# A change to a kernel

A Trainium2 kernel in Tile. Each change is traced through the code before it is run; then its result is given, and at the end why.

## The inputs

From the reference program:

~~~python
D_MODEL = 1024
BATCH = 1
SEQ = 1024
DEPTH = 1
RWKV_WIDTH = D_MODEL // 2
RWKV_HEAD = 64
RWKV_HEADS = RWKV_WIDTH // RWKV_HEAD
DECAY_RANK = 64
AAA_RANK = 64
GATE_RANK = 128
RWKV_SPLITS = (RWKV_WIDTH, 2 * RWKV_WIDTH, 3 * RWKV_WIDTH,
               3 * RWKV_WIDTH + DECAY_RANK, 3 * RWKV_WIDTH + DECAY_RANK + AAA_RANK)
N_RWKV_COLS = 3 * RWKV_WIDTH + DECAY_RANK + AAA_RANK + GATE_RANK
LNX_EPS = 64e-5
S5_WIDTH = D_MODEL // 2
S5_GROUP = 16
S5_GROUPS = S5_WIDTH // S5_GROUP
S5_STATE = 64
STEP_MIN = 1e-3
STEP_MAX = 1e-1
N_IN_COLS = N_RWKV_COLS + S5_WIDTH + 2 * D_MODEL
D_FF = 256 * ((8 * D_MODEL // 3 + 255) // 256)
CONV_WIDTH = 3
NORM_EPS = 1e-6
kernel_name = 'hybrid_rwkv7_s5_gated_merge_convffn'
~~~

The reference program's inputs, by name, type and shape:

~~~text
x: float32 [1, 1024, 1024]
norm_mix_pre: float32 [1, 1024]
norm_mix_post: float32 [1, 1024]
norm_ffn_pre: float32 [1, 1024]
norm_ffn_post: float32 [1, 1024]
w_in: float32 [1, 1024, 4352]
b_gate: float32 [1, 2048]
rwkv_shift_mu: float32 [1, 1792]
rwkv_w0: float32 [1, 512]
rwkv_w2: float32 [1, 64, 512]
rwkv_a0: float32 [1, 512]
rwkv_a2: float32 [1, 64, 512]
rwkv_g2: float32 [1, 128, 512]
rwkv_k_k: float32 [1, 512]
rwkv_k_a: float32 [1, 512]
rwkv_r_k: float32 [1, 8, 64]
rwkv_lnx_w: float32 [1, 512]
rwkv_lnx_b: float32 [1, 512]
s5_a_re: float32 [1, 32, 64]
s5_a_im: float32 [1, 32, 64]
s5_b_re: float32 [1, 32, 64, 16]
s5_b_im: float32 [1, 32, 64, 16]
s5_c_re: float32 [1, 32, 16, 64]
s5_c_im: float32 [1, 32, 16, 64]
s5_d: float32 [1, 512]
s5_log_step: float32 [1, 32]
s5_w_glu: float32 [1, 512, 512]
s5_b_glu: float32 [1, 512]
w_branch_rwkv: float32 [1, 512, 1024]
w_branch_s5: float32 [1, 512, 1024]
w_out: float32 [1, 1024, 1024]
ffn_w_up: float32 [1, 1024, 5632]
ffn_conv_w: float32 [1, 3, 5632]
ffn_conv_b: float32 [1, 5632]
ffn_w_down: float32 [1, 2816, 1024]
~~~

## The kernel

This version passes the check below. Parts that the changes do not touch are left out, as marked.

~~~python
import math
from contextlib import ExitStack
import numpy as np
import concourse.bass as bass
import concourse.tile as tile
from concourse import mybir
F32 = mybir.dt.float32
F32R = mybir.dt.float32r
I32 = mybir.dt.int32
AF = mybir.ActivationFunctionType
ALU = mybir.AluOpType
AX = mybir.AxisListType
# ... lines 13 to 21 left out
HALF = (slice(0, 64), slice(64, 128))
# ... lines 23 to 27 left out
for _n, _c in (("g_mix_pre", 8), ("g_mix_post", 8), ("g_ffn_pre", 8), ("g_ffn_post", 8),
               ("b_gate", 16), ("mu", 14), ("w0", 4), ("a0", 4), ("k_k", 4), ("k_a", 4),
               ("r_k", 4), ("lnx_w", 4), ("lnx_b", 4), ("b_glu", 4),
               ("cw0", 44), ("cw1", 44), ("cw2", 44), ("cb", 44)):
# ... lines 32 to 36 left out
for _n, _c in (("ident", 128), ("gmask", 128), ("ones_bd", 128), ("nrow", 128),
# ... lines 38 to 41 left out
def _constants():
# ... lines 43 to 51 left out
    put("nrow", np.broadcast_to(p[None, :], (128, 128)))
    put("smask", np.broadcast_to((np.arange(512) % 64 != 0)[None, :], (128, 512)))
    return c
class Kern:
# ... lines 56 to 63 left out
    def nm(self, s):
        self.n += 1
        return f"{s}_{self.n}"
    def t4(self, shape):
        return self.s5p.tile(list(shape), F32, tag="T4", name=self.nm("t4"), bufs=NT4)
# ... lines 69 to 91 left out
    def cst(self, name):
        o, n = CST[name]
        return self.csts[:, o:o + n]
    def rsqrt(self, x, n, tag):
        nc = self.nc
        V = nc.vector
# ... lines 98 to 110 left out
    def load_w(self, *srcs, pool=None):
# ... lines 112 to 114 left out
        with self.tc.high_priority(HPW):
            for src in srcs:
                for o in range(0, src.shape[1], 512):
# ... lines 118 to 123 left out
                    nc.scalar.copy(h[:, :n], f[:, :n])
                    nc.vector.tensor_tensor(l[:, :n], f[:, :n], h[:, :n].bitcast(F32), ALU.subtract)
# ... lines 126 to 128 left out
    def mm3_steps(self, ps, w, wk, xh, xl):
        wh, wl = w
        n = len(xh)
        for k in range(n):
            j = wk + k
            self.open += (k == 0) - (k == n - 1)
            o = slice(j % 4 * 128, j % 4 * 128 + 128)
# ... lines 136 to 144 left out
    def drive(self, lanes):
        lanes = [[prio, gen, 0.0] for prio, gen in lanes]
        while lanes:
            for lane in lanes:
                prio, gen, ready = lane
                if self.fill and not self.pause and self.credit < 0:
                    continue
                if ready() if callable(ready) else ready <= self.now:
                    with self.tc.high_priority(prio):
                        r = next(gen, None)
                    if r is None:
                        lanes.remove(lane)
                    else:
                        self.now += r[0]
                        self.credit -= PACE * r[0] * (r[2] if len(r) > 2 else 1)
                        lane[2] = r[1] if callable(r[1]) else self.now + r[1]
                    break
            else:
                if not self.background():
                    t = [x[2] for x in lanes if not callable(x[2])]
                    assert t, "no lane can run"
                    self.now = min(t)
# ... lines 167 to 179 left out
    def split(self, hi, lo, x, eng=None):
        self.nc.scalar.copy(hi, x)
        (eng or self.nc.vector).tensor_tensor(lo, x, hi.bitcast(F32), ALU.subtract)
    def split_half(self, hi, lo, x, eng=None):
        self.nc.scalar.mul(hi, x, 0.5)
        self.nc.vector.scalar_tensor_tensor(lo, x, 0.5, hi.bitcast(F32), ALU.mult, ALU.subtract)
# ... lines 186 to 204 left out
    def rstd(self, ss, eps, scale):
        v = self.small.tile([128, 4], F32, tag="rv", name=self.nm("rv"), bufs=2)
        self.nc.vector.tensor_scalar(v, ss[:, :4], scale, eps, ALU.mult, ALU.add)
        return self.rsqrt(v, 4, "nr")
    def spread(self, bc, y):
        for tb in range(4):
            self.nc.tensor.transpose(bc[:, tb * 128:(tb + 1) * 128], y[:, tb:tb + 1].to_broadcast([128, 128]),
                                     self.cst("ident"))
    def setup(self):
# ... lines 214 to 216 left out
        nc.gpsimd.dma_start(self.csts[:, 0:128], self.a["cst"][:, 0:128])
        nc.gpsimd.dma_start(self.vecs, self.a["vec"])
        nc.gpsimd.dma_start(self.csts[:, 128:NCST], self.a["cst"][:, 128:NCST])
# ... lines 220 to 239 left out
    def s5_setup(self):
        nc, V = self.nc, self.nc.vector
# ... lines 242 to 244 left out
        with self.tc.tile_pool(name="s5tmp", bufs=1) as pool:
# ... lines 246 to 269 left out
            def exp_parts(x):
# ... lines 271 to 278 left out
                k2 = tt(k, k1, ALU.subtract)
# ... lines 280 to 303 left out
            rho = tt(rho1, t_, ALU.subtract)
            e = tt(rho1, rho, ALU.subtract)
            e = tt(e, t_, ALU.subtract)
            rlo = stt(n, -C3, e, ALU.mult, ALU.add)
            rr = tt(rho, rlo, ALU.add)
            PI_ = 3.1415925
            def sincos(x):
# ... lines 311 to 314 left out
                nc.scalar.activation(co, ab, AF.Sin, bias=self.hpi, scale=-1.0)
# ... lines 316 to 332 left out
            qi = tt(tt(u1, u2, ALU.subtract), rd, ALU.mult)
            m = rnd(rho, 8.0 / TWO_PI)
            p8 = ts(rho, 8.0, None, ALU.mult)
# ... lines 336 to 341 left out
            s["fh"] = c.tile([128, 32], F32, name="s5fh")
            s["fl"] = c.tile([128, 32], F32, name="s5fl")
            y = ts(f, 1.5 * 2.0 ** 11, None, ALU.add)
            ts(y, -1.5 * 2.0 ** 11, None, ALU.add, out=s["fh"])
            V.tensor_tensor(s["fl"], f, s["fh"], ALU.subtract)
# ... lines 347 to 350 left out
            wi = tt(u1, u2, ALU.subtract)
            def halves(top, bot, name):
                y = c.tile([128, 32], F32, name=name)
                for (x, sg), sl in ((top, slice(0, 64)), (bot, slice(64, 128))):
# ... lines 355 to 358 left out
            s["w3"] = halves((wr, 1), (wi, 1), "s5w3")
            s["w4"] = halves((wi, -1), (wr, 1), "s5w4")
            r2 = tt(r, r, ALU.mult)
            r4 = tt(r2, r2, ALU.mult)
            s["rho"] = c.tile([128, 32], F32, name="s5rho")
            V.tensor_tensor(s["rho"], r4, r4, ALU.mult)
# ... lines 365 to 370 left out
            for w in (1, 2, 4):
                br = ar[:, w:w + 1, :].to_broadcast([128, w, 32])
                bi = ai[:, w:w + 1, :].to_broadcast([128, w, 32])
                xr_, xi_ = ar[:, 1:w + 1, :], ai[:, 1:w + 1, :]
                t1 = pool.tile([128, w, 32], F32, name=self.nm("pw"))
                t2 = pool.tile([128, w, 32], F32, name=self.nm("pw"))
                V.tensor_tensor(t1, xr_, br, ALU.mult)
                V.tensor_tensor(t2, xi_, bi, ALU.mult)
                V.tensor_tensor(ar[:, w + 1:2 * w + 1, :], t1, t2, ALU.subtract)
                t1 = pool.tile([128, w, 32], F32, name=self.nm("pw"))
                t2 = pool.tile([128, w, 32], F32, name=self.nm("pw"))
                V.tensor_tensor(t1, xr_, bi, ALU.mult)
                V.tensor_tensor(t2, xi_, br, ALU.mult)
                V.tensor_tensor(ai[:, w + 1:2 * w + 1, :], t1, t2, ALU.add)
            s["ar"], s["ai"] = ar, ai
            q1 = c.tile([128, 9, 32], F32, name="s5q1")
            q2 = c.tile([128, 9, 32], F32, name="s5q2")
            V.tensor_copy(q1[0:64], ar[0:64])
            V.tensor_scalar(q1[64:128], ai[64:128], -1.0, None, ALU.mult)
            V.tensor_scalar(q2[0:64], ai[0:64], -1.0, None, ALU.mult)
            V.tensor_scalar(q2[64:128], ar[64:128], -1.0, None, ALU.mult)
            s["q1"], s["q2"] = q1, q2
            s["d"] = c.tile([16, 32], F32, name="s5d")
            nc.sync.dma_start(s["d"], a["s5_d"])
    def s5_load(self, b):
        g8 = slice(b * 8, b * 8 + 8)
        self.s5w[b] = []
        for n, j in (("s5_b", 0), ("s5_b", 1), ("s5_c", 0), ("s5_c", 1)):
            t = self.s5c.tile([128, 8, 16], F32, tag=f"{n}{j}", name=self.nm(n), bufs=2)
            self.nc.sync.dma_start(t, self.a[n][j, :, g8, :])
            self.s5w[b].append(t)
    def s5_tables(self, b, d):
        nc, V, G, A = self.nc, self.nc.vector, self.nc.gpsimd, self.nc.scalar
        s, a = self.s5, self.a
        g8 = slice(b * 8, b * 8 + 8)
        mm = nc.tensor.matmul
        def bc_c(x):
            return x[:, g8].unsqueeze(2).to_broadcast([128, 8, 16])
        bre, bim, cre, cim = self.s5w[b]
        def small():
            return self.s5p.tile([128, 8, 16], F32, tag="sml", bufs=6, name=self.nm("sml"))
        def lin(out, x, p, y, q, op, eng):
            t1, t2 = small(), small()
            eng.tensor_tensor(t1, x, p, ALU.mult)
            eng.tensor_tensor(t2, y, q, ALU.mult)
            eng.tensor_tensor(out, t1, t2, op)
# ... lines 417 to 423 stand in the diff
            V.tensor_tensor(t.rearrange("p g j c -> p j g c"), x.unsqueeze(1).to_broadcast([128, 8, 8, 16]),
                            p[:, 0:8, g8].unsqueeze(3).to_broadcast([128, 8, 8, 16]), ALU.mult)
        V.tensor_tensor(w, w, wt, ALU.add)
        ca = self.s5p.tile([128, 8, 9, 16], F32, tag="ca", name=self.nm("ca"), bufs=2)
        ct = self.s5p.tile([128, 8, 9, 16], F32, tag="ct", name=self.nm("ct"))
        cb = self.s5p.tile([128, 8, 9, 16], F32, tag="cb", name=self.nm("cb"), bufs=2)
        def tab(eng, t, x, q, j0):
            eng.tensor_tensor(t[:, :, j0:9, :].rearrange("p g j c -> p j g c"), x.unsqueeze(1).to_broadcast([128, 9 - j0, 8, 16]),
                              q[:, j0:9, g8].unsqueeze(3).to_broadcast([128, 9 - j0, 8, 16]), ALU.mult)
# ... lines 433 to 442 stand in the diff
        for g in range(8):
            nc.tensor.transpose(ps[:, g], w[:, g], self.cst("ident"))
        A.copy(wT[:, :, 0:2, :], ps.rearrange("p g (a n) -> p g a n", n=64))
        A.mul(wT[:, :, 2, :], ps[:, :, 0:64], -1.0)
        yield 1.0, 0
        kpad = self.s5p.tile([16, 8, 15, 16], F32, tag="kpad", name=self.nm("kpad"))
        G.memset(kpad[:, :, 0:7, :], 0.0)
        ps = self.chk().rearrange("p (g n) -> p g n", n=128)
        for g in range(8):
            mm(ps[0:16, g], bb[:, g, :], ca[:, g, 0:8, :], start=g % 4 == 0, stop=True, skip_group_check=True)
        A.copy(kpad[:, :, 7:15, :], ps[0:16].rearrange("p g (j c) -> p g j c", c=16))
        dg = self.s5p.tile([16, 8, 16], F32, tag="dg", name=self.nm("dg"))
        o, _ = CST["ident"]
        V.tensor_tensor(dg, self.csts[0:16, o:o + 16].unsqueeze(1).to_broadcast([16, 8, 16]),
                        s["d"][:, g8].unsqueeze(2).to_broadcast([16, 8, 16]), ALU.mult)
        V.tensor_tensor(kpad[:, :, 7, :], kpad[:, :, 7, :], dg, ALU.add)
        toep = self.t4(shape=(128, 8, 8, 16))
# ... lines 460 to 502 stand in the diff
        yield 3.6, T_SCAN
        ps = self.chk().rearrange("p (g n) -> p g n", n=128)
        for g in range(8):
            mm(ps[:, g], toep[:, g], u8[:, g, :], start=g % 4 == 0, stop=False, skip_group_check=True)
            mm(ps[:, g], ca[:, g, 1:9, :], z[:, g, :], start=False, stop=False, skip_group_check=True)
            mm(ps[:, g], cb[:, g, 1:9, :], rot[:, g, :], start=False, stop=True, skip_group_check=True)
        A.copy(y8, ps)
        nc.sync.dma_start(ys.rearrange("j c g n -> (j c) g n"), y8)
        yield 5.4, 0
    def rwkv_setup(self):
        nc = self.nc
        self.S = self.rk.tile([128, 4, 64], F32, name="S")
        nc.gpsimd.memset(self.S, 0.0)
        self.rkb = self.rk.tile([128, 4, 128], F32, name="rkb")
        for p in range(4):
            nc.vector.tensor_scalar(self.rkb[:, p], self.cst("ones_bd"), self.vec("r_k", p), None, ALU.mult)
    def tg(self, tag, bufs, shape=(128, 512), dt=F32, pool=None):
        return (pool or self.rk).tile(list(shape), dt, tag=tag, name=self.nm(tag), bufs=bufs)
    def rwkv_tiles(self, d, g, th):
        pool = self.rk if g else self.rka
        d["ar"] = self.tg("ar", 1, (128, 2, 8, 128), pool=pool)
        d["bk"] = self.tg(f"bk{g}", 1, (128, 2, 8, 128), pool=self.rka)
        d["gr"] = self.tg("gr", 1, (128, 2, 8, 2, 128), pool=pool)
        d["V"] = self.tg(f"V{g}", 1, (128, 8, 2, 64))
        d["md"] = self.md[th][g]
        d["bv"] = self.dram.tile([2, 128, 512], F32, tag="bv", name=self.nm("bv"), bufs=3)
    def rwkv_front(self, d, g, th, pt, start):
        nc, V, G, A = self.nc, self.nc.vector, self.nc.gpsimd, self.nc.scalar
        mm = nc.tensor.matmul
        o = slice(th * 512, th * 512 + 512)
        ident = self.cst("ident")
        def c64(x):
            return x.rearrange("p (c t) -> p c t", t=64)
        def ld(src):
            t = self.tg("ld", NLD)
            nc.sync.dma_start(t, src[:, o])
            return t
        L = []
        for u in range(2):
            p = 2 * g + u
            ar, bk = d["ar"][:, u], d["bk"][:, u]
            gf = d["gr"][:, u].rearrange("p c h t -> p (c h t)")
            e = dict(p=p, ar=ar, bk=bk, ar0=ar[:, :, 0:64], ar1=ar[:, :, 64:128], bk0=bk[:, :, 0:64], bk1=bk[:, :, 64:128],
                     kk=gf[:, 0:512], yb=gf[:, 512:1024], pe=gf[:, 1024:1544].rearrange("p (c t) -> p c t", t=65))
            L.append(e)
        for n, x in (("k", self.RKV[4:]), ("tz", self.TZ), ("ta", self.TA)):
# ... lines 549 to 551 left out
        for e in L:
            A.activation(e["kk"], e["k"], AF.Square, scale=self.vec("k_k", e["p"]))
            e["r"] = ld(self.RKV[e["p"]])
        for e in L:
            p, tz = e["p"], e["tz"]
            V.tensor_tensor_scan(tz, self.cst("smask"), tz, 0.0, ALU.mult, ALU.add)
            A.activation(e["bk1"], c64(e["ta"]), AF.Identity, bias=self.ka_1[:, p:p + 1], scale=self.ka_h[:, p:p + 1])
            V.tensor_tensor(e["bk1"], e["bk1"], c64(e["k"]), ALU.mult)
        yield 0, T_SQ
        for e in L:
            e["st"] = self.rp((128, 4, 2))
            for tb in range(4):
                mm(e["st"][:, tb], e["kk"][:, tb * 128:(tb + 1) * 128], self.cst("ones_bd")[:, 0:128:64], start=tb == 0,
                   stop=True, skip_group_check=True)
        for e in L:
# ... lines 567 to 569 left out
            A.copy(c64(e["yb"]), y.unsqueeze(2).to_broadcast([128, 8, 64]))
        for e in L:
            p, tz = e["p"], e["tz"]
            G.memset(e["pe"][:, :, 0:1], 1.0)
            A.activation(e["pe"][:, :, 1:65], c64(tz), AF.Exp, scale=-0.5 * CDEC)
            A.activation(tz, tz, AF.Exp, scale=0.5 * CDEC)
            A.copy(pt[:, :, p], e["pe"][:, :, 64])
# ... lines 577 to 592 left out
        gm = self.cst("gmask").unsqueeze(1).to_broadcast([128, 4, 128])
        for u, e in enumerate(L):
            bk, ar = e["bk"], e["ar"]
            for q in range(2):
                ps = [x.rearrange("p (c t) -> p c t", t=128) for x in self.cz()]
                for c in range(4 * q, 4 * q + 4):
                    for k in range(2):
                        for h, sl in enumerate(HALF):
                            mm(ps[h][HALF[h ^ k], c % 4], bk[sl, c, 64 * k:64 * k + 64], ar[sl, c], start=c % 4 == 0,
# ... lines 602 to 614 left out
            else:
                self.masked += 1
# ... lines 617 to 621 left out
    def rwkv_nat(self, d, last):
        A, T = self.nc.scalar, self.nc.tensor
        nat = [[x.rearrange("p (c h i) -> p c h i", h=2, i=64) for x in self.cz()] for u in range(2)]
        pv = [self.rp((128, 8, 64)) for u in range(1 if last else 2)]
        for u in range(2):
            for c in range(8):
                T.transpose(nat[u][c // 4][:, c % 4].rearrange("p h i -> p (h i)"), d["bk"][:, u, c], self.cst("ident"))
# ... lines 629 to 631 left out
        for u in range(2):
            for q in range(2):
                to = d["bkn"][:, u, 4 * q:4 * q + 4]
                A.copy(to[:, :, 0], nat[u][q][:, :, 0])
                for k, sl in enumerate(HALF):
                    A.copy(to[HALF[1 - k], :, 1], nat[u][q][sl, :, 1])
        return pv[0]
    def nat_v(self, d, u, pv):
        ps = pv.rearrange("p (c h) i -> p c h i", h=2)
        for c in range(4):
            self.nc.tensor.transpose(ps[:, c].rearrange("p h i -> p (h i)"), d["v"][u][:, 128 * c:128 * c + 128],
                                     self.cst("ident"))
        to = d["V"][:, :, u].rearrange("p (c k) i -> p c k i", k=2)
        for k, sl in enumerate(HALF):
            for h in range(2):
                self.nc.scalar.copy(to[HALF[1 - h], :, k], ps[sl, :, h])
    def rwkv_inv(self, ds, th):
        nc, V = self.nc, self.nc.vector
# ... lines 650 to 658 left out
        with self.tc.high_priority(HPW):
            mt, x2 = (t.rearrange("p (q t) -> p q t", t=32) for t in (mt, x))
            self.nc.scalar.copy(x2[:, 0, 1:2], tie[:, 0, 0:1])
            V.tensor_copy(x2[:, 0, 1:32], mt[:, 0, 1:32])
            for q in range(1, 31):
# ... lines 664 to 666 left out
                V.tensor_tensor(tv, x2[:, 0:n, q:q + 1].to_broadcast([128, n, m]),
                                mt[:, q:q + 1, q + 1:32].to_broadcast([128, n, m]), ALU.mult)
# ... lines 669 to 677 left out
    def rwkv_level(self, ds):
        A, V = self.nc.scalar, self.nc.vector
        mm = self.nc.tensor.matmul
        lo, hi = (slice(0, 32), slice(64, 96)), (slice(32, 64), slice(96, 128))
# ... lines 682 to 684 left out
        for d, xz in zip(ds, Z):
            A.copy(xz[:, :, 0, 0:1], tie[:, 0:2, 0:1])
# ... lines 687 to 698 left out
        for p, xz in zip(P, Z):
            for u in range(2):
                for h in range(2):
                    A.copy(xz[hi[h], u], p[u][hi[h], 0])
# ... lines 703 to 708 left out
        for d, p in zip(ds, P):
            for u in range(2):
                for h in range(2):
                    A.copy(d["gr"][lo[h], u, :, h, 32:64], p[u][lo[h], 1])
        yield 1.6, T_LV
    def chain_v(self, ds, c):
# ... lines 715 to 717 left out
        for g, d in enumerate(ds):
            V, gr, bkn = d["V"], d["gr"], d["bkn"]
            for u in range(2):
                j = 2 * g + u
                for h, own in enumerate(HALF):
                    sl = HALF[1 - h]
                    mm(z[0][own, 0, j], gr[sl, u, c, h, 0:64], V[sl, c, u], start=j == 0, **kw)
                    mm(z[1][sl, 0, j], gr[sl, u, c, h, 64:128], V[sl, c, u], start=j == 0, **kw)
                for h, own in enumerate(HALF):
                    sl = HALF[1 - h]
                    mm(z[0][own, 1, j], bkn[sl, u, c, h], V[sl, c, u], start=False, **kw)
    def rwkv_chain(self, ds, pt, th):
        nc, V, A = self.nc, self.nc.vector, self.nc.scalar
# ... lines 731 to 735 left out
        for c in range(8):
            z = self.z.pop(c)
            for j, u, d in J:
                for k in (1, 0):
                    for h, sl in enumerate(HALF):
                        mm(z[k][HALF[h ^ k], 0, j], d["ar"][sl, u, c, 64 * k:64 * k + 64], S[sl, j], **kw)
            p1 = self.small.tile([128, 4, 64], F32, tag="p1", name=self.nm("p1"), bufs=1)
            A.copy(p1, z[0][:, 0])
            yield 0.85, T_CH, 1.4
            for j, u, d in J:
                for h, sl in enumerate(HALF):
                    mm(z[1][sl, 1, j], d["gr"][sl, u, c, h, 0:64], p1[sl, j], **kw)
# ... lines 748 to 752 left out
            for j, u, d in J:
                for h, sl in enumerate(HALF):
                    mm(z[0][sl, 1, j], d["bkn"][sl, u, c, h], U[sl, j], **kw)
            for j, u, d in J:
                for h, sl in enumerate(HALF):
                    mm(z[1][HALF[1 - h], 0, j], d["gr"][sl, u, c, h, 64:128], U[sl, j], **kw)
            V.tensor_tensor(S, S, z[0][:, 1], ALU.add)
            V.tensor_tensor(S, S, pt[:, c].unsqueeze(2).to_broadcast([128, 4, 64]), ALU.mult)
            o = 64 * (c % 2)
            for h in range(2):
                A.copy(self.yn[o:o + 64, :, c // 2, :, h], z[1][HALF[1 - h], 0].rearrange("p (g u) i -> p g u i", u=2))
            self.chunks += 2 if th == 0 else 0
            yield 0.85, T_CH, 1.4
    def rwkv_out(self, ds, th, latency):
        nc, V, G, A = self.nc, self.nc.vector, self.nc.gpsimd, self.nc.scalar
        o = slice(th * 512, th * 512 + 512)
        for g in range(2):
# ... lines 770 to 773 left out
            V.tensor_tensor(yn, yn, mean.unsqueeze(2).to_broadcast([128, 16, 64]), ALU.subtract)
# ... lines 775 to 781 left out
            V.tensor_tensor(yn, yn, y.unsqueeze(2).to_broadcast([128, 16, 64]), ALU.mult)
        yield 0, latency
        for g, d in enumerate(ds):
            ps = [self.rp((128, 4, 128)) for u in range(2)]
            for u in range(2):
                for c in range(4):
                    nc.tensor.transpose(ps[u][:, c], self.yn[:, g, c, u], self.cst("ident"))
            for u in range(2):
                p = 2 * g + u
                y1 = self.tg("ld", NLD)
                A.activation(y1, ps[u].rearrange("p c t -> p (c t)"), AF.Identity, bias=self.vec("lnx_b", p),
                             scale=self.vec("lnx_w", p))
# ... lines 794 to 801 left out
        for th in range(2):
# ... lines 803 to 813 left out
    def norm(self, th, xs, pool):
# ... lines 815 to 829 left out
        nc.scalar.copy(rbc, bc)
# ... lines 831 to 836 left out
    def shifted(self, ps, mt, th):
        V = self.nc.vector
        y = self.ev()
        mu = self.vec("mu", mt)
        self.nc.scalar.activation(y, ps, AF.Identity, scale=self.mu1[:, mt:mt + 1])
# ... lines 842 to 847 left out
    def shifted_into(self, xs, mt):
        nc = self.nc
        def use(th, ps):
            y = self.shifted(ps, mt, th)
            if mt == 12:
                nc.scalar.activation(y[0:64], y[0:64], AF.Tanh)
            else:
                nc.scalar.activation(y, y, AF.Tanh, scale=0.5)
                nc.vector.tensor_scalar(y, y, 1.0, 0.5, ALU.add, ALU.mult)
            xs.append((self.lx(), self.lx()))
            self.split(*xs[-1], y)
        return use
    def lowrank(self, xs, js):
        nc = self.nc
        for j, hb, dst in js:
            w = self.load_w(self.a["w_lr"][j])
            for th in range(2):
                for p in range(4):
                    ps = self.gmp()
                    yield from self.mm3_steps(ps, w, p, [xs[th][0]], [xs[th][1]])
                    t = self.ev()
                    if hb is None:
                        nc.scalar.copy(t, ps)
                    else:
                        nc.scalar.activation(t, ps, AF.Tanh, bias=self.hb[hb][:, p:p + 1], scale=0.5)
                    if dst is self.TZ:
                        nc.scalar.activation(t, t, AF.Identity, bias=self.ones1, scale=1.0)
                    nc.sync.dma_start(dst[p][:, th * 512:th * 512 + 512], t)
    def rkv(self, p):
        for mt in (4 + p, p, 8 + p):
            def use(th, ps):
                y = self.shifted(ps, mt, th)
                self.nc.sync.dma_start(self.RKV[mt][:, th * 512:th * 512 + 512], y)
            yield from self.inproj((mt, use))
    def mix_in(self):
        def mixed(a, b, n):
            for i, c in enumerate(a):
                yield c
                if i % n == n - 1:
                    c = next(b, None)
                    if c is not None:
                        yield c
            yield from b
        self.load_u8(self.stored)
        xs = [[], []]
        yield from self.inproj((12, self.shifted_into(xs[0], 12)))
        yield from mixed(self.rkv(0), self.lowrank(xs[0], ((0, "w0", self.TZ), (1, "a0", self.TA))), 3)
        yield from self.inproj((13, self.shifted_into(xs[1], 13)))
        yield from mixed(self.rkv(1), self.lowrank(xs[1], ((2, None, self.TG),)), 4)
# ... lines 897 to 902 stand in the diff
            self.nc.scalar.activation(t, ps, AF.Tanh, bias=self.hb["b_gate"][:, m:m + 1], scale=0.5)
            self.nc.sync.dma_start(self.GT[m][:, th * 512:th * 512 + 512], t)
        yield from self.inproj(*((18 + m, lambda th, ps, m=m: use(m, th, ps)) for m in ms))
    def load_u8(self, b):
        self.nc.sync.dma_start(self.u8[b], self.US[b].rearrange("i c g n -> (i c) g n"))
        self.s5_in_done = b
    def s5_in(self, pool):
        w = [self.load_w(self.a["w_in"][14 + b], pool=pool if b > 1 else None) for b in range(4)]
        for th in range(2):
            h = self.h[th]
            ps = [self.gmp() for b in range(4)]
            steps = [self.mm3_steps(ps[b], w[b], 0, [x[0] for x in h], [x[1] for x in h]) for b in range(4)]
            for k in range(NK):
                for b in range(4):
                    yield next(steps[b])
            for b in range(4):
                next(steps[b], None)
                y = self.ev((128, 8, 64))
                self.nc.scalar.copy(y.rearrange("p i n -> p n i"), ps[b].rearrange("p (n j) -> p n j", j=8)[:, :, ::-1])
                self.nc.sync.dma_start(self.US[b].rearrange("i c g n -> (c g) i n")[:, :, th * 64:th * 64 + 64], y)
                if self.stored is not None:
                    self.load_u8(self.stored)
                    self.stored = None
                if th:
                    self.stored = b
    def pair(self, where, k):
        hp = self.hp[where]
        return tuple(hp.tile([128, 512], F32R, tag=f"{n}{k}", name=self.nm(n), bufs=1) for n in ("hh", "hl"))
    def lx(self):
        return self.lxp.tile([128, 512], F32R, tag="lx", name=self.nm("lx"))
    def s5_y(self, t, b, th, y):
        self.nc.sync.dma_start(t, self.YU[b].rearrange("j c g n -> (c g) j n")[:, :, th * 64:th * 64 + 64])
        self.nc.scalar.activation(y.rearrange("p (n j) -> p j n", j=8), t, AF.Gelu_apprx_tanh)
        return y
    def glu_tile(self, m, xs, t, y, br, to):
        nc = self.nc
        w = self.load_w(self.a["w_glu"][m])
        ps = self.gmp()
        yield from self.mm3_steps(ps, w, 0, [x[0] for x in xs], [x[1] for x in xs])
        nc.scalar.activation(t, ps, AF.Tanh, bias=self.hb["b_glu"][:, m:m + 1], scale=0.5)
        nc.vector.scalar_tensor_tensor(t, t, 1.0, y(), ALU.add, ALU.mult)
        br.append(to())
        self.split_half(*br[-1], t)
    def gate(self, j, m, th, br, t, out):
        nc = self.nc
        w = self.load_w(self.a["w_br"][j, m])
        with self.tc.high_priority(HPW):
            (nc.gpsimd if th and not j else nc.sync).dma_start(t, self.GT[8 * j + m][:, th * 512:th * 512 + 512])
        ps = self.gmp()
        yield from self.mm3_steps(ps, w, 0, [b[0] for b in br], [b[1] for b in br])
# ... lines 953 to 1039 left out
    def post_norm(self, src, ss, th, gain, resid, store, squares=None):
        nc = self.nc
        o = slice(th * 512, th * 512 + 512)
# ... lines 1043 to 1065 left out
    def outproj(self, th, mg, mx):
        nc, hp = self.nc, self.hp[th]
        for m in range(NK):
# ... lines 1069 to 1074 left out
            nc.scalar.copy(y, ps)
# ... lines 1076 to 1106 left out
    def prep_t(self, j):
        V = self.nc.vector
# ... lines 1109 to 1113 left out
        for n in range(4):
            x = self.tm()
            a, b = ((b12, b11), (b22, t[0] if t else None), (b22, b12), (b21, t[1] if n > 1 else None))[n]
            V.tensor_tensor(x, a, b, ALU.subtract)
# ... lines 1118 to 1121 left out
    def conv1(self, ps, i, th):
# ... lines 1123 to 1125 left out
        nc.scalar.activation(y, ps, AF.Identity, bias=self.vec("cb", i), scale=self.vec("cw2", i))
# ... lines 1127 to 1137 left out
        yield from self.mm3_steps(ps, w, 0, [h[0] for h in self.h[th]], [h[1] for h in self.h[th]])
# ... lines 1139 to 1150 left out
    def fast_weights(self, i, a1):
        nc, V, hp = self.nc, self.nc.vector, self.hp[1]
        L, R = slice(0, 512), slice(512, 1024)
# ... lines 1154 to 1158 left out
        s, r1, r2 = self.upt("s"), self.upt("r1", bufs=2), self.upt("r2")
        nc.sync.dma_start(r1, self.a["w_up"][i])
        nc.sync.dma_start(r2, self.a["w_up"][FT + i])
# ... lines 1162 to 1164 left out
        V.tensor_tensor(s[:, L], r2[:, L], r2[:, R], ALU.add)
        V.tensor_tensor(s[:, R], s[:, L], r1[:, L], ALU.subtract)
        s12 = two(s, pair(1))
        V.tensor_tensor(r2[:, L], r1[:, L], r2[:, L], ALU.subtract)
        s3 = two(r2, pair(2))
        V.tensor_tensor(r1[:, R], r1[:, R], s[:, R], ALU.subtract)
# ... lines 1171 to 1173 left out
    def product(self, ps, w, xs, first):
        (wh, wl), o = w
        mm = self.nc.tensor.matmul
        for k, (xh, xl) in enumerate(xs):
            c = slice(o + k * 128, o + k * 128 + 128)
# ... lines 1179 to 1181 left out
    def fast_up(self, begun):
        V, A = self.nc.vector, self.nc.scalar
        b22 = self.h[1][4:8]
        xs = {3: b22, 4: self.T[3], 5: self.T[0], 6: self.T[1], 7: self.T[2]}
        def keep(n, i, ps):
            t = self.hp[1].tile([128, 512], F32, tag=f"h{'hl'[i % 2]}{n}", name=self.nm("p"), bufs=1)
            A.copy(t, ps)
            return t
        def conv2(z, i):
            y = self.upt("y", bufs=3)
            A.activation(y, z, AF.Identity, bias=self.vec("cb", i), scale=self.vec("cw2", i))
# ... lines 1193 to 1195 left out
        def finish(d):
            i = d["i"]
            self.product(d["b"], d["w"][4], xs[4], False)
            A.copy(d["val"][:, 0:512], d["b"])
# ... lines 1200 to 1204 left out
        def first(i, d):
            d["p1"] = keep(0, i, d["b"])
            V.tensor_tensor(d["gate"][:, 0:512], d["p1"], d["a"], ALU.add)
# ... lines 1208 to 1243 left out
    def down(self, dq0, dqf, dqt, dqa, dqs, dqb):
        nc, V, A = self.nc, self.nc.vector, self.nc.scalar
# ... lines 1246 to 1279 left out
        def sub(o, x, y):
            V.tensor_tensor(o, x, y, ALU.subtract)
        def p1(g):
# ... lines 1283 to 1286 left out
        def p2(g):
# ... lines 1288 to 1314 left out
        def step(op, q, m, ps, start, stop):
            (wh, wl), (xh, xl) = op
            c, x = slice(q * 512 + m * 128, q * 512 + m * 128 + 128), slice(q * 512, q * 512 + 512)
# ... lines 1318 to 1351 left out
        def outputs(th, src, bc, xs, part=range(NK)):
# ... lines 1353 to 1362 left out
        def keep1(m):
            f[0][m] = ft(f"p{m}")
            A.copy(f[0][m], b[m])
# ... lines 1366 to 1368 left out
        def keep2(m):
            f[1][m] = ft(f"q{m}")
            A.copy(f[1][m], b[m])
        def c22(m):
            y = f[1][4 + m] = ft(f"r{m}")
            A.copy(y, b[m])
            add(y, y, x[m])
        def c21(m):
            y = f[0][4 + m] = ft(f"s{m}")
            A.copy(y, b[m])
# ... lines 1379 to 1388 left out
        def middle(g):
# ... lines 1390 to 1394 left out
            elif g == 1:
# ... lines 1396 to 1398 left out
                A.copy(d["bc"], bc)
# ... lines 1400 to 1402 left out
        product(p1, b, True, keep1)
        product(p2, x, True, c11)
# ... lines 1405 to 1417 left out
    def build(self):
        tc, nc = self.tc, self.nc
        with tc.tile_pool(name="const", bufs=1) as self.const, tc.tile_pool(name="small", bufs=1) as self.small, \
# ... lines 1421 to 1435 left out
            with tc.manual_schedule(engines={mybir.EngineType.PE}), \
                    tc.tile_pool(name="pad", bufs=1, side="right") as pad:
                self.nc.gpsimd.memset(pad.tile([128, 8], F32, name="pad"), 0.0)
                with tc.tile_pool(name="hp0", bufs=1, side="right") as hp0, \
                        tc.tile_pool(name="hp1", bufs=1, side="right") as hp1, ExitStack() as tops:
                    self.hp = (hp0, hp1)
                    with ExitStack() as low:
# ... lines 1443 to 1445 left out
                        self.ps = tops.enter_context(tc.tile_pool(name="psd", **psum))
                        self.nrm = low.enter_context(tc.tile_pool(name="nrm", bufs=1))
                        mx = []
                        with tc.tile_pool(name="work2", bufs=NT2B) as self.work:
                            self.mix_out(mx)
                        self.early_stack.close()
                        self.topp = tops.enter_context(tc.tile_pool(name="topp", bufs=1, side="right"))
                        self.y1p = low.enter_context(tc.tile_pool(name="y1p", bufs=1))
                        self.work = low.enter_context(tc.tile_pool(name="work3", bufs=NT2C))
                        self.y1, self.T = [None] * NK, [[] for _ in range(4)]
                        self.fill, self.fill_prio = [self.first_units(0)], 0
                        self.drive([(HP2, self.mid_norms(1, mx))])
                        self.drain()
                        for j, _ in enumerate(self.parts(self.first_units(1), 4)):
                            self.prep_t(j)
                        begun = {}
                        for i in (NFIRST, NFIRST + 1):
                            wh, wl = self.load_w(self.a["w_up"][i])
                            begun[i] = self.begin(i, {n + 1: ((wh[n], wl[n]), 0) for n in range(2)})
                    with tc.tile_pool(name="upz", bufs=1) as upz, tc.tile_pool(name="ups", bufs=1) as ups, \
                            tc.tile_pool(name="upr", bufs=1) as upr, tc.tile_pool(name="upy", bufs=1) as upy:
                        self.up = dict(zg=upz, zv=upz, h0=upz, s=ups, h1=ups, l1=ups, h2=ups, l2=ups, r1=upr, r2=upr,
                                       l0=upr, y=upy)
                        self.fast_up(begun)
                with ExitStack() as st:
                    def pool(n, **k):
                        return st.enter_context(tc.tile_pool(name=n, bufs=1, **k))
                    right = [pool(n, side="right") for n in ("dq0", "dqf", "dqt")]
                    left = [pool(n) for n in ("dqa", "dqs", "dqb")]
                    self.ps = pool("psw", space=PSUM)
                    self.down(*right, *left)
    def parts(self, gen, n):
        for i, _ in enumerate(gen):
            if i % (16 * NFIRST // n) == 0:
                yield
    def mix_out(self, mx):
        mg = []
        merge = self.merge_rk(self.first, mg)
        with self.tc.high_priority(HPW):
            next(merge)
        self.fill += [merge, self.outproj(1, mg, mx)]
        self.drive([(HP2, self.mid_norms(0, self.mx0))])
        self.drain()
    def front_half(self):
        tc = self.tc
        self.h = [None, None]
        self.now = self.credit = 0.0
# ... lines 1493 to 1499 stand in the diff
            self.ps, self.ngm = self.psx, 4
            self.u8 = [u8p.tile([128, 8, 128], F32, name=f"u8_{b}") for b in range(4)]
            with tc.tile_pool(name="xp", bufs=1) as xp:
                with tc.high_priority(HPN):
                    xs = [self.load_x(0, xp)]
                    self.setup()
                    self.s5w = {}
                    self.s5_load(0)
                    self.s5_load(1)
                    for _ in self.norm(0, xs[0], xp):
                        pass
                    xs.append(self.load_x(1, xp))
                self.fill = [self.s5_in(xp), self.mix_in()] + [self.gate_tiles(m) for m in range(14)] + [
                    self.merge_loads(), self.gate_tiles(14, 15)]
                self.outs, self.yr = 0, []
                self.drive([(HPN, self.norm(1, xs[1], xp))])
                self.drain(lambda: self.stored == 3)
                with tc.high_priority(HP):
                    self.s5_setup()
# ... lines 1519 to 1525 stand in the diff
        with tc.tile_pool(name="rk", bufs=1) as self.rk, tc.tile_pool(name="evb", bufs=NEV) as self.evp, \
                tc.tile_pool(name="psy", bufs=1, space=PSUM) as self.psx:
            self.ps, self.ngm = self.psx, 2
            self.rwkv_setup()
            self.wfp = self.rk
            self.ds = [[{}, {}], [{}, {}]]
            self.fronts, self.masked, self.preps, self.chains, self.chunks, self.outs, self.z = 0, 0, 0, 0, 0, 0, {}
            self.md = [self.dram.tile([2, 2, 32, 32, 32], F32, name=f"md{th}") for th in range(2)]
            self.pts = [self.tg("pt", 2, (128, 8, 4)) for th in range(2)]
            mg, self.mx0 = [], []
            self.drive([(HP2, self.prep_lane(0)), (HP2, self.prep_lane(1)), (HP2, self.chain_lane()), (HP, self.out_lane(mg))])
            self.drain(lambda: self.mark)
            self.wfp = None
    def s5_lane(self):
        for b in range(4):
            yield 0, lambda: self.s5_in_done >= b and self.tabs >= b
            yield from self.s5_batch(b, self.s5d[b], self.YU[b])
            self.s5_done = b
    def tab_lane(self):
        for b in range(4):
            yield 0, lambda: self.s5_done >= b - 2
            yield from self.s5_tables(b, self.s5d[b])
            if b < 2:
                self.s5_load(b + 2)
# ... lines 1550 to 1556 stand in the diff
            self.fronts += 1
            if g:
                yield from self.rwkv_inv(self.ds[th], th)
                yield 0, T_INV
                self.preps += 1
    def chain_lane(self):
        for th in range(2):
            ds = self.ds[th]
            yield 0, lambda: self.fronts >= 2 * th + 1
            self.rwkv_nat(ds[0], 0)
            yield 2.0, lambda: self.preps > th
            yield from self.rwkv_level(ds)
            yield 0, lambda: self.outs >= 2 * th
            yield from self.rwkv_chain(ds, self.pts[th], th)
            if th:
                self.early_stack.close()
                self.early = self.early_stack.enter_context(self.tc.tile_pool(name="early", bufs=1, side="right"))
                self.chained = True
            self.chains += 1
    def out_lane(self, mg):
        for th in range(2):
            yield 0, lambda: self.chains > th
            out = self.rwkv_out(self.ds[th], th, T_LE if th else T_LN)
            wait = next(out)
            if th:
                self.s5_inputs()
                self.urgent.append(self.glu_s5())
                self.first = []
                self.fill.append(self.merge_s5(self.first))
            yield wait
            yield from out
# ... lines 1588 to 1594 stand in the diff
T_LN, T_LE = 32.0, 20.0
T_X = 8.0
T_N0, T_RS, T_N1, T_N2, T_N4, T_N5, T_N3 = 2.5, 4.0, 2.2, 5.0, 1.6, 40.0, 2.0
NET = 5
MGAP = 2
PACE, CREDIT = 0.8, 2.0
NLD = 10
NWH = 4
NWL = 4
NWF = 2
NEV = 3
NFIRST = 4
DGROUPS = ((0, 1), (2, 3), (10,), (4, 5), (6, 7), (8, 9))
OUTORD = ((0, 1, 2, 3, 4, 5, 6, 7), (4, 5, 6, 7, 0, 1, 2, 3))
NT2C = 7
NSET = 3
NSB = 2
NT4 = 8
NG = 12
ADDV = (1, 3, 5, 7)
ACCV = (1, 3, 5, 6, 7)
MIDP = 150
HPW, HPN = 400000, 500000
HP, HP2 = 100000, 200000
NT2B = 25
NTX = 6
NTM = 4
_INS = ("x", "w_in", "vec", "cst", "w_lr", "w_glu", "w_br", "w_out", "w_up", "w_down",
        "s5_a", "s5_ls", "s5_b", "s5_c", "s5_d")
def _layout(i):
    i = {k: np.asarray(v) for k, v in i.items()}
    f = {k: v[0] for k, v in i.items()}
    p = np.arange(512).reshape(4, 8, 16).transpose(0, 2, 1).reshape(-1)
    q = np.arange(f["w_in"].shape[1])
    q[14 * 128:18 * 128] = 14 * 128 + p
    f["w_in"] = f["w_in"][:, q]
    f["s5_w_glu"], f["s5_b_glu"] = f["s5_w_glu"][p][:, p], f["s5_b_glu"][p]
    f["w_branch_s5"] = f["w_branch_s5"][p]
    def tiles(w):
        k, m = w.shape
        return np.ascontiguousarray(w.reshape(k // 128, 128, m // 128, 128).transpose(2, 1, 0, 3)).reshape(m // 128, 128, k)
    vec = {"g_mix_pre": f["norm_mix_pre"], "g_mix_post": f["norm_mix_post"], "g_ffn_pre": f["norm_ffn_pre"],
           "g_ffn_post": f["norm_ffn_post"], "b_gate": f["b_gate"], "mu": f["rwkv_shift_mu"], "w0": f["rwkv_w0"],
           "a0": f["rwkv_a0"], "k_k": f["rwkv_k_k"], "k_a": f["rwkv_k_a"], "r_k": f["rwkv_r_k"].reshape(-1),
           "lnx_w": f["rwkv_lnx_w"], "lnx_b": f["rwkv_lnx_b"], "b_glu": f["s5_b_glu"],
           "cw0": f["ffn_conv_w"][0], "cw1": f["ffn_conv_w"][1], "cw2": f["ffn_conv_w"][2], "cb": f["ffn_conv_b"]}
    vec = np.concatenate([vec[n].reshape(-1, 128).T for n in VEC], axis=1)
# ... lines 1642 to 1645 left out
    return {
        "x": np.ascontiguousarray(f["x"].T), "w_in": tiles(f["w_in"]), "vec": np.ascontiguousarray(vec),
        "cst": _constants(), "w_lr": lr, "w_glu": tiles(f["s5_w_glu"]),
# ... lines 1649 to 1671 left out
~~~

## The check

Each version is built for the chip and then run in the instruction-level simulator with its race detector on. The run must end, and the outputs must be finite and agree with the reference within bounds. A version can fail by a data race, a semaphore race, a deadlock, NaN or inf, wrong values, a read of memory that it has not written, or a refusal by the build. The simulator fills memory that was never written with NaN and refuses most reads of bytes that still belong to an earlier tile. Tile gives a tile its slot at its first write; tiles of one tag take their slots in the order in which the code first writes them, while other ready work may be reordered; a deadlock over slots is found when the kernel is built.

## Change 1, to the kernel above

~~~diff
--- before.py
+++ after.py
@@ -417,7 +417,8 @@
         bb, bw, bx = small(), small(), small()
         lin(bb, bre, bc_c(s["q3"]), bim, bc_c(s["q4"]), ALU.add, V)
         lin(bw, bre, bc_c(s["w3"]), bim, bc_c(s["w4"]), ALU.add, V)
-        lin(bx, bre, bc_c(s["w4"]), bim, bc_c(s["w3"]), ALU.subtract, V)
+        A.mul(bx[HALF[0]], bw[HALF[1]], -1.0)
+        A.copy(bx[HALF[1]], bw[HALF[0]])
         w = self.t4(shape=(128, 8, 8, 16))
         wt = self.t4(shape=(128, 8, 8, 16))
         for t, x, p in ((w, bw, s["ar"]), (wt, bx, s["ai"])):
@@ -433,10 +434,8 @@
         tab(V, ca, cre, s["q1"], 0)
         tab(V, ct, cim, s["q2"], 0)
         V.tensor_tensor(ca, ca, ct, ALU.add)
-        ct2 = self.s5p.tile([128, 8, 9, 16], F32, tag="ct", name=self.nm("ct"))
-        tab(V, cb, cre, s["q2"], 1)
-        tab(V, ct2, cim, s["q1"], 1)
-        V.tensor_tensor(cb[:, :, 1:9, :], cb[:, :, 1:9, :], ct2[:, :, 1:9, :], ALU.subtract)
+        A.copy(cb[HALF[0], :, 1:9, :], ca[HALF[1], :, 1:9, :])
+        A.mul(cb[HALF[1], :, 1:9, :], ca[HALF[0], :, 1:9, :], -1.0)
         yield 0, T_TAB if b else T_TAB0
         wT = self.s5p.tile([128, 8, 3, 64], F32, tag="wT", name=self.nm("wT"))
         ps = self.chk().rearrange("p (g n) -> p g n", n=128)
@@ -460,43 +459,41 @@
         for i in range(8):
             nc.sync.dma_start(toep[16 * i:16 * i + 16], kpad[:, :, i:i + 8, :])
         cs, sn, ph = self.t4(shape=(128, 8, 128)), self.t4(shape=(128, 8, 128)), self.t4(shape=(128, 8, 128))
-        nrow = self.cst("nrow").unsqueeze(1).to_broadcast([128, 8, 128])
-        def bc_n(x):
-            return x[:, g8].unsqueeze(2).to_broadcast([128, 8, 128])
-        V.tensor_tensor(ph, nrow, bc_n(s["fh"]), ALU.mult)
+        for t, f in ((ph, s["fh"]), (sn, s["fl"])):
+            for g in range(8):
+                A.activation(t[:, g], self.cst("nrow"), AF.Identity, scale=f[:, b * 8 + g:b * 8 + g + 1])
         V.tensor_scalar(cs, ph, MAGIC, -MAGIC, ALU.add, ALU.add)
         V.tensor_tensor(ph, ph, cs, ALU.subtract)
-        V.tensor_tensor(sn, nrow, bc_n(s["fl"]), ALU.mult)
         V.tensor_tensor(ph, ph, sn, ALU.add)
         V.tensor_scalar(cs, ph, MAGIC, -MAGIC, ALU.add, ALU.add)
         V.tensor_tensor(ph, ph, cs, ALU.subtract)
         A.activation(cs, ph, AF.Abs)
         A.activation(sn, ph, AF.Sin, scale=SIN_SCALE)
         A.activation(cs, cs, AF.Sin, bias=self.hpi, scale=-SIN_SCALE)
-        d.update(ca=ca, cb=cb, cs=cs, sn=sn, toep=toep, wT=wT)
+        A.copy(ph, s["rho"][:, g8].unsqueeze(2).to_broadcast([128, 8, 128]))
+        G.memset(ph[:, :, 0:1], 0.0)
+        d.update(ca=ca, cb=cb, cs=cs, sn=sn, toep=toep, wT=wT, ph=ph)
         yield 1.8, T_TRIG
     def s5_batch(self, b, d, ys):
         nc, V, G, A = self.nc, self.nc.vector, self.nc.gpsimd, self.nc.scalar
         s = self.s5
         mm = nc.tensor.matmul
-        ca, cb, cs, sn, toep, wT = (d[n] for n in ("ca", "cb", "cs", "sn", "toep", "wT"))
+        ca, cb, cs, sn, toep, wT, ph = (d[n] for n in ("ca", "cb", "cs", "sn", "toep", "wT", "ph"))
         u8 = self.u8[b]
         z = self.t4(shape=(128, 8, 128))
-        G.memset(z[:, :, 0:1], 0.0)
         rot = self.t4(shape=(128, 8, 128))
+        G.memset(rot[:, :, 0:1], 0.0)
         yield 0, T_US
         p1, p2 = (self.chk().rearrange("p (g n) -> p g n", n=128) for _ in range(2))
         for p, o in ((p1, 0), (p2, 1)):
             for g in range(8):
                 mm(p[:, g], wT[:, g, o:o + 2, :], u8[:, g, :], start=g % 4 == 0, stop=True, skip_group_check=True)
         r2 = self.t4(shape=(128, 8, 128))
-        V.tensor_tensor(rot, p1, cs, ALU.mult)
-        V.tensor_tensor(r2, p2, sn, ALU.mult)
-        V.tensor_tensor(rot, rot, r2, ALU.add)
-        for g in range(8):
-            gg = b * 8 + g
-            V.tensor_tensor_scan(z[:, g, 1:128], s["rho"][:, gg:gg + 1].to_broadcast([128, 127]),
-                                 rot[:, g, 0:127], 0.0, ALU.mult, ALU.add)
+        lead, turn = (slice(None), slice(None), slice(0, 127)), rot[:, :, 1:128]
+        V.tensor_tensor(turn, p1[lead], cs[lead], ALU.mult)
+        V.tensor_tensor(r2[lead], p2[lead], sn[lead], ALU.mult)
+        V.tensor_tensor(turn, turn, r2[lead], ALU.add)
+        V.tensor_tensor_scan(*(t.rearrange("p g n -> p (g n)") for t in (z, ph, rot)), 0.0, ALU.mult, ALU.add)
         V.tensor_tensor(rot, z, sn, ALU.mult)
         V.tensor_tensor(z, z, cs, ALU.mult)
         y8 = self.t4(shape=(128, 8, 128))
@@ -897,6 +894,7 @@
         self.mixed_in = True
         for p in (2, 3):
             yield from self.rkv(p)
+        self.all_in = True
     def gate_tiles(self, *ms):
         def use(m, th, ps):
             t = self.ev()
@@ -1493,7 +1491,7 @@
         self.urgent, self.wfs, self.wfp = [], 0, None
         self.pause, self.fill_prio, self.acc = False, HPW, {}
         self.mark, self.chained = False, False
-        self.s5_in_done, self.stored, self.mixed_in, self.open = -1, None, False, 0
+        self.s5_in_done, self.stored, self.mixed_in, self.all_in, self.open = -1, None, False, False, 0
         with tc.tile_pool(name="lxp", bufs=4) as self.lxp, tc.tile_pool(name="s5c", bufs=1) as self.s5c, \
                 tc.tile_pool(name="u8p", bufs=1) as u8p, tc.tile_pool(name="eva", bufs=NEVA) as self.evp, \
                 tc.tile_pool(name="psx", bufs=1, space=PSUM) as self.psx:
@@ -1519,7 +1517,7 @@
             with tc.tile_pool(name="s5p", bufs=1) as self.s5p:
                 self.s5d = [{} for _ in range(4)]
                 self.tabs = self.s5_done = -1
-                self.drive([(HP, self.s5_lane()), (HP, self.tab_lane())])
+                self.drive([(HP2, self.s5_lane()), (HP, self.tab_lane())])
                 self.drain(lambda: self.mixed_in and not self.open)
         self.early_stack = ExitStack()
         self.rka = self.early_stack.enter_context(tc.tile_pool(name="rka", bufs=1, side="right"))
@@ -1550,7 +1548,7 @@
             self.tabs = b
     def prep_lane(self, g):
         for th in range(2):
-            yield 0, (lambda: self.masked >= 2 * th + 1) if g else (lambda: self.chunks >= 14 * th)
+            yield 0, (lambda: self.masked >= 2 * th + 1 and self.all_in) if g else (lambda: self.chunks >= 14 * th)
             d = self.ds[th][g]
             self.rwkv_tiles(d, g, th)
             yield from self.rwkv_front(d, g, th, self.pts[th], (lambda: self.chains >= 1) if th > g else T_LD)
@@ -1588,7 +1586,7 @@
             self.outs += 2
             if th == 0:
                 self.fill += [self.merge(mg), self.outproj(0, mg, self.mx0)]
-T_US, T_TAB0, T_TAB, T_TRIG, T_SCAN = 5.0, 20.0, 20.0, 12.0, 13.0
+T_US, T_TAB0, T_TAB, T_TRIG, T_SCAN = 5.0, 20.0, 16.0, 12.0, 9.0
 T_LD, T_SQ, T_LT = 6.0, 3.0, 3.5
 NEVA = 4
 T_KN, T_BK, T_GR, T_NF, T_MT, T_INV, T_LV, T_CH = 7.0, 5.0, 4.0, 5.0, 8.0, 43.0, 1.0, 0.8
~~~

### Trace

1. The diff, hunk by hunk.
- Hunk 1: `bx` becomes two ScalarE half-swaps of `bw`; two fewer `sml` tiles per batch.
- Hunk 2: `cb[:, :, 1:9, :]` becomes two ScalarE half-swaps of `ca`; `ct2` goes.
- Hunk 3, tables: `ph` and `sn` are filled by 16 activations with a pointer scale; `ph` is refilled with `rho` and handed on in `d`.
- Hunk 3, batch: the memset moves from `z` to `rot`, `rot` is shifted one column, and eight scans become one of 1024 elements. Tag `T4`, `NT4 = 8`.
- Hunks 4, 5, 7: flag `all_in` gates `prep_lane(1)`.
- Hunk 6: `s5_lane` moves to `HP2`.
- Hunk 8: `T_TAB` 20 to 16, `T_SCAN` 13 to 9.

2. Is the new `bx` the old one? `w3 = (wr; wi)`, `w4 = (-wi; wr)`. Then `bw` top = bre·wr − bim·wi and bottom = bre·wi + bim·wr. Old `bx` top = −bre·wi − bim·wr = −(`bw` bottom), and old bottom = bre·wr − bim·wi = `bw` top. The identity needs `bre` and `bim` equal on both partition halves. The layout of `s5_b` is left out; `w3` holding the real and imaginary part of one state on the two halves fits that layout. Signs agree.

3. `cb`: `q1 = (ar; -ai)`, `q2 = (-ai; -ar)`. `ca` top = cre·ar − cim·ai, bottom = −cre·ai − cim·ar. Old `cb` top = −cre·ai − cim·ar = `ca` bottom. Old bottom = −cre·ar + cim·ai = −(`ca` top). Both new lines match. Only `cb[:, g, 1:9, :]` is read, and that range is written. Each copy has one tensor input of 64 partitions starting at 0 or 64, taken through dim 0, so no second input has to share its start.

4. Phase tables. For b = 0, g = 0 the scale is column 0; for b = 3, g = 7 it is column 31 of a `[128, 32]` tile. `nrow` is `[128, 128]`, as is `t[:, g]`. `sn` is read in `ph + sn` before `A.activation(sn, ph, AF.Sin, ...)` overwrites it. First-write order changes from ph, cs, sn to ph, sn, cs. `A.copy(ph, rho...)` follows both readers of `ph` on ScalarE, and the memset of column 0 overlaps it in the same tile, a tracked write after write.

5. The merged scan computes state = ph·state + rot. At column 0 of each group ph = 0 and rot = 0, so z = 0 and the carry from the previous group is cut. At n ≥ 1, z[n] = rho·z[n−1] + turned[n−1], the old recurrence. `z` is written in full. `r2` column 127 stays unwritten, and only `r2[lead]` is read. Values hold.

6. `T4` lifetimes. Tables(b) write w, wt, toep, ph, sn, cs. `wt` dies at `w + wt` and `w` at the transposes. Before the change `ph` died inside tables, leaving 3 tiles per batch; now toep, ph, sn, cs all live into batch(b), which is 4. Batch(b) writes rot, r2, z, y8. `r2` dies at the add, `ph` at the scan, and `toep` at the last matmuls. Batch(b) peaks at 4 + rot + one of r2 or z = 6 slots.

7. How far do tables run ahead? `tab_lane` waits on `s5_done >= b - 2`, and `s5_done` starts at −1, so tables 0 and 1 are free. `s5_lane` is first in the list and takes every turn for which it is ready. The order of issue, in `self.now` units:
- Tables(0) part 1, a wait of 20, parts 2 and 3 back to back, then `yield 1.8, T_TRIG` at time t, lane ready at t+12.
- `self.tabs = 0` is set only on that resumption. The lane yields a condition that is true, and `s5_lane` then runs batch(0) part A: `rot` memset, `yield 0, T_US`, ready at +5.
- Tables(1) part 1 is issued at +0: w1 and wt1 are written, and the lane is ready at +16.
- Batch(0) part B at +5: r2, z; `yield 3.6, T_SCAN` gives ready at 5 + 3.6 + 9 = 17.6 or later. With the old constants this was 21.6 against 20.
- At +16 the tab lane is ready first: tables(1) parts 2 and 3 come before batch(0) part C, unless background work steps `now` past 17.6. `background` is left out.

8. Slots in that order. After tables(0): toep0, ph0, sn0, cs0 = 4. rot0 makes 5, w1 6, wt1 7, and wt1 is freed, 6. r2 makes 7 and is freed. z0 makes 7; the scan frees ph0, 6. `rot = z·sn` and `z·cs` free sn0 and cs0, leaving toep0, rot0, z0, w1 = 4. The transposes free w1, 3. toep1, ph1, sn1, cs1 make 7. y8 is first written by `A.copy(y8, ps)` in part C and takes the eighth slot. The count fits exactly, with none spare; the old code stood at 7 after ph1 died. In the other order, part C first, it is lower.

9. Steady state. After part C, toep0, z0, rot0 and y8 drain, leaving four tiles of batch 1. `tabs = 1` is set 12 units after tables(1) part 3, by which time batch(0) has ended, since part C follows within 2 units. `s5_done = 0` admits tables(2), and the pattern of step 7 repeats for b = 1, 2. Could tables(b+1) finish before batch(b) starts, giving 8 live tiles and no slot for `rot`? That needs `s5_in_done < b` for 16 units. `load_u8` has run for 0 to 2 by `drain(lambda: self.stored == 3)`. For 3 it is the first line of `mix_in`, and no tables(4) exist. Batch(3) has no competitor and peaks at 6.

10. Does a slot wait cross the manual TensorE order? Allocations that wait on a release wait on VectorE work issued earlier, or on the y8 store of the previous batch, whose matmuls precede in TensorE order. toep(b+1) to cs(b+1) need nothing from part C of batch b, by the count of 7. No cycle forms. `chk()` is left out, and its calls are unchanged.

11. `all_in`. Group 1 reads `RKV` of p = 2, 3, which `mix_in` stores last, so the gate adds order. `mix_in` advances through `background` while the lanes wait, and it prints no wait on `prep_lane(1)`. `prep_lane(0)` for th = 1 waits on `chunks >= 14`, as before. The flag is initialised in `front_half` ahead of its first test.

12. Weighing. The algebra of both half-swaps and of the scan closes. No tile grows, and every new read has a writer. The riskiest point is the longer life of `ph` in tag `T4`: at `A.copy(y8, ps)` seven slots are held and `NT4 = 8` supplies the eighth, because the scan and the two multiplies release ph, sn and cs first. A deadlock at build is the leading residual risk, resting on timing inside `background`. The version is expected to pass.

Verdict before the run: it passes the check (chance of passing: 74 in 100).

### Result

The version passed the check.

## Why change 1 passed

A near version produced NaN or inf:

~~~text
NonfiniteError: RKV7_98 has 65536 nan elements, 100%
~~~

From that version to this one:

~~~diff
--- before.py
+++ after.py
@@ -895,4 +895,5 @@
         for p in (2, 3):
             yield from self.rkv(p)
+        self.all_in = True
     def gate_tiles(self, *ms):
         def use(m, th, ps):
@@ -1491,5 +1492,5 @@
         self.pause, self.fill_prio, self.acc = False, HPW, {}
         self.mark, self.chained = False, False
-        self.s5_in_done, self.stored, self.mixed_in, self.open = -1, None, False, 0
+        self.s5_in_done, self.stored, self.mixed_in, self.all_in, self.open = -1, None, False, False, 0
         with tc.tile_pool(name="lxp", bufs=4) as self.lxp, tc.tile_pool(name="s5c", bufs=1) as self.s5c, \
                 tc.tile_pool(name="u8p", bufs=1) as u8p, tc.tile_pool(name="eva", bufs=NEVA) as self.evp, \
@@ -1548,5 +1549,5 @@
     def prep_lane(self, g):
         for th in range(2):
-            yield 0, (lambda: self.masked >= 2 * th + 1) if g else (lambda: self.chunks >= 14 * th)
+            yield 0, (lambda: self.masked >= 2 * th + 1 and self.all_in) if g else (lambda: self.chunks >= 14 * th)
             d = self.ds[th][g]
             self.rwkv_tiles(d, g, th)
~~~

The weakest place was the order in which the code issues the DRAM stores and loads of `RKV`. `rwkv_front` for g = 1 loads `self.RKV[4:]` at p = 2·1 + u, so p = 3 reads `RKV[7]`. `rkv(3)` stores that tile with mt = 4 + 3, in the last trip of `for p in (2, 3): yield from self.rkv(p)`. `self.mixed_in = True` is set before that loop, so `drain(lambda: self.mixed_in and not self.open)` does not cover it; the rest of `mix_in` runs as background work beside `prep_lane`.

Tile derives dependencies from the access history in trace order, so a load traced before its store gets no wait on it. The near version gated g = 1 on `self.masked >= 2 * th + 1` alone. Its message, "RKV7_98 has 65536 nan elements, 100%", fits one load of 128 × 512 = 65536 elements finding nothing written; the message names the tensor, and the `ld` of `k` is likely the reader.

In the passing version `self.all_in = True` follows the loop, and `and self.all_in` holds the lane until those stores are traced. The earlier kernel had the same weak gate and was likely protected only by pacing, its longer waits letting background work advance further. Behaviour on the chip: not run.

The trace in hindsight. The forecast was right. Step 11 held the deciding fact: group 1 reads `RKV` of p = 2, 3, "which `mix_in` stores last". It was treated as extra order rather than as necessary. Step 12 ranked the `T4` count as riskiest; the near version shows the `all_in` gate was the line that mattered. Step 10 is incomplete: in the order of step 8 all eight slots are held at `y8`, and the next tile, `rot` of batch 1, can take the slot of toep0, z0 or rot0, whose last readers are the part C matmuls on TensorE, a release that the step does not list. Those matmuls precede in TensorE order, so its conclusion stands. The pass settles the `T4` deadlock doubt of steps 7 to 10, when the kernel is built, and the equal-halves assumption of steps 2 and 3, in the simulator only. Steps resting on left-out lines include 2 and 3 (layouts of `s5_b`, `s5_c` among others), 7, 9 and 11 (`background`, `drain`), 10 (`chk()`).

To carry over. When a change alters the wait constants or work of interleaved generator lanes, list each DRAM tile a later lane loads and find the flag that is set after its store is traced; a flag set before the last stores, as `mixed_in` is, leaves the order to pacing.
